# Keeping the low parts of the first half's weights in DRAM for reuse by the second half, with the hand-built preparation of the first weight unit

A Trainium2 kernel in Tile, reviewed for correctness before it was run.

## The reference

~~~python
import math
import jax, jax.numpy as jnp
from jax import lax
import numpy as np
D_MODEL = 1024
BATCH = 1
SEQ = 1024
DEPTH = 1
DEC_BATCH = 8
DEC_SEQ = 1
PAST_LEN = 8192
PAGE_SIZE = 128
D_CONV = D_MODEL
CONV_A_WIDTH = 31
D_SSM = D_MODEL
SSM_HEAD_DIM = 64
SSM_HEADS = D_SSM // SSM_HEAD_DIM
SSM_GROUPS = 2
D_STATE = 128
SSM_CONV_WIDTH = 4
SSM_CHUNK = 128
D_XBC = D_SSM + 2 * SSM_GROUPS * D_STATE
D_MIX = D_CONV + D_SSM
D_IN = 2 * D_CONV + D_SSM + D_XBC + SSM_HEADS
D_FF = 2816
FFN_RES_WEIGHT = 0.5
NORM_EPS = 1e-5
kernel_name = "hybrid_conformerconv_ssd_macaron_step"
def rms_norm(x, g):
    xf = x.astype(jnp.float32)
    y = xf * lax.rsqrt(jnp.mean(xf * xf, axis=-1, keepdims=True) + NORM_EPS)
    return (y * g.astype(jnp.float32)).astype(x.dtype)
def layer_norm(x, g, b):
    xf = x.astype(jnp.float32)
    mu = jnp.mean(xf, axis=-1, keepdims=True)
    xc = xf - mu
    var = jnp.mean(xc * xc, axis=-1, keepdims=True)
    y = xc * lax.rsqrt(var + NORM_EPS) * g.astype(jnp.float32) + b.astype(jnp.float32)
    return y.astype(x.dtype)
def grouped_rms_norm(y, g, n_groups):
    b, l, c = y.shape
    yg = y.reshape(b, l, n_groups, c // n_groups)
    yg = yg * lax.rsqrt(jnp.mean(yg * yg, axis=-1, keepdims=True) + NORM_EPS)
    return yg.reshape(b, l, c) * g.astype(jnp.float32)
def swiglu_ffn(x, w_gate, w_up, w_down):
    return (jax.nn.silu(x @ w_gate) * (x @ w_up)) @ w_down
def causal_dwconv(u, buf, w, bias):
    k_minus_1 = buf.shape[1]
    ext = jnp.concatenate([buf.astype(u.dtype), u], axis=1)
    y = lax.conv_general_dilated(
        ext, w[:, None, :].astype(u.dtype), window_strides=(1,), padding="VALID",
        dimension_numbers=("NWC", "WIO", "NWC"), feature_group_count=u.shape[-1])
    new_buf = ext[:, ext.shape[1] - k_minus_1:]
    return y + bias.astype(u.dtype), new_buf
def ssd_scan(x, dt, A, Bm, Cm, h0):
    b, l, H, P = x.shape
    G, N = Bm.shape[2], Bm.shape[3]
    R = H // G
    Q = min(SSM_CHUNK, l)
    pad = (-l) % Q
    if pad:
        padf = lambda a: jnp.pad(a, [(0, 0), (0, pad)] + [(0, 0)] * (a.ndim - 2))
        x, dt, Bm, Cm = padf(x), padf(dt), padf(Bm), padf(Cm)
    c = (l + pad) // Q
    X = (x * dt[..., None]).reshape(b, c, Q, G, R, P)
    a = (dt * A).reshape(b, c, Q, G, R)
    a_cs = jnp.cumsum(a, axis=2)
    Bc = Bm.reshape(b, c, Q, G, N)
    Cc = Cm.reshape(b, c, Q, G, N)
    seg = a_cs[:, :, :, None] - a_cs[:, :, None, :]
    causal = jnp.tril(jnp.ones((Q, Q), dtype=bool))[None, None, :, :, None, None]
    Lmat = jnp.exp(jnp.where(causal, seg, -jnp.inf))
    CB = jnp.einsum("bcign,bcjgn->bcijg", Cc, Bc)
    y_diag = jnp.einsum("bcijg,bcijgr,bcjgrp->bcigrp", CB, Lmat, X)
    decay_to_end = jnp.exp(a_cs[:, :, -1:] - a_cs)
    s_local = jnp.einsum("bcjgn,bcjgr,bcjgrp->bcgrpn", Bc, decay_to_end, X)
    chunk_decay = jnp.exp(a_cs[:, :, -1])
    def step(h, inp):
        s, d = inp
        return h * d[..., None, None] + s, h
    h_final, h_prev = lax.scan(step, h0.reshape(b, G, R, P, N),
                               (jnp.swapaxes(s_local, 0, 1), jnp.swapaxes(chunk_decay, 0, 1)))
    h_prev = jnp.swapaxes(h_prev, 0, 1)
    y_off = jnp.einsum("bcign,bcgrpn,bcigr->bcigrp", Cc, h_prev, jnp.exp(a_cs))
    y = (y_diag + y_off).reshape(b, c * Q, H, P)[:, :l]
    return y, h_final.reshape(b, H, P, N)
def decoder_layer(x, conv_a_buf, conv_b_buf, ssm_state, p):
    (ffn1_norm, ffn1_w_gate, ffn1_w_up, ffn1_w_down, mix_norm, w_in,
     conv_dw_w, conv_dw_b, conv_ln_g, conv_ln_b,
     ssm_conv_w, ssm_conv_b, ssm_dt_bias, ssm_a_log, ssm_d, ssm_norm,
     w_out, ffn2_norm, ffn2_w_gate, ffn2_w_up, ffn2_w_down) = p
    x = x + FFN_RES_WEIGHT * swiglu_ffn(rms_norm(x, ffn1_norm), ffn1_w_gate, ffn1_w_up, ffn1_w_down)
    h = rms_norm(x, mix_norm)
    bsz, l, _ = h.shape
    proj = h @ w_in
    cuts = [D_CONV, 2 * D_CONV, 2 * D_CONV + D_SSM, 2 * D_CONV + D_SSM + D_XBC]
    glu_a, glu_b, z, xbc, dt_raw = jnp.split(proj, cuts, axis=-1)
    u = glu_a * jax.nn.sigmoid(glu_b)
    ua, new_conv_a = causal_dwconv(u, conv_a_buf, conv_dw_w, conv_dw_b)
    ya = jax.nn.silu(layer_norm(ua, conv_ln_g, conv_ln_b))
    xbc_c, new_conv_b = causal_dwconv(xbc, conv_b_buf, ssm_conv_w, ssm_conv_b)
    xbc_c = jax.nn.silu(xbc_c).astype(jnp.float32)
    xs, Bm, Cm = jnp.split(xbc_c, [D_SSM, D_SSM + SSM_GROUPS * D_STATE], axis=-1)
    dt = jax.nn.softplus(dt_raw.astype(jnp.float32) + ssm_dt_bias.astype(jnp.float32))
    A = -jnp.exp(ssm_a_log.astype(jnp.float32))
    xs_h = xs.reshape(bsz, l, SSM_HEADS, SSM_HEAD_DIM)
    ys, new_ssm = ssd_scan(xs_h, dt, A,
                           Bm.reshape(bsz, l, SSM_GROUPS, D_STATE),
                           Cm.reshape(bsz, l, SSM_GROUPS, D_STATE),
                           ssm_state.astype(jnp.float32))
    ys = ys + ssm_d.astype(jnp.float32)[:, None] * xs_h
    ys = ys.reshape(bsz, l, D_SSM) * jax.nn.silu(z.astype(jnp.float32))
    ys = grouped_rms_norm(ys, ssm_norm, SSM_GROUPS).astype(x.dtype)
    x = x + jnp.concatenate([ya, ys], axis=-1) @ w_out
    x = x + FFN_RES_WEIGHT * swiglu_ffn(rms_norm(x, ffn2_norm), ffn2_w_gate, ffn2_w_up, ffn2_w_down)
    return x, new_conv_a, new_conv_b, new_ssm.astype(ssm_state.dtype)
def setup_inputs(seed: int = 0) -> dict:
    key = jax.random.key(seed)
    ks = jax.random.split(key, 32)
    f32 = jnp.float32
    L = DEPTH
    def nrm(k, shape, scale):
        return scale * jax.random.normal(k, shape, f32)
    def gain(k, shape):
        return 1.0 + 0.02 * jax.random.normal(k, shape, f32)
    dt0 = jnp.exp(jax.random.uniform(ks[0], (L, SSM_HEADS), f32, math.log(1e-3), math.log(1e-1)))
    dt_bias = dt0 + jnp.log(-jnp.expm1(-dt0))
    return {
        "x_prompt": nrm(ks[1], (BATCH, SEQ, D_MODEL), 1.0),
        "x_sample": nrm(ks[2], (DEC_BATCH, DEC_SEQ, D_MODEL), 1.0),
        "state_conv_a": nrm(ks[3], (L, DEC_BATCH, CONV_A_WIDTH - 1, D_CONV), 0.5),
        "state_conv_b": nrm(ks[4], (L, DEC_BATCH, SSM_CONV_WIDTH - 1, D_XBC), 0.5),
        "state_ssm": nrm(ks[5], (L, DEC_BATCH, SSM_HEADS, SSM_HEAD_DIM, D_STATE), 0.1),
        "ffn1_norm": gain(ks[6], (L, D_MODEL)),
        "ffn1_w_gate": nrm(ks[7], (L, D_MODEL, D_FF), D_MODEL ** -0.5),
        "ffn1_w_up": nrm(ks[8], (L, D_MODEL, D_FF), D_MODEL ** -0.5),
        "ffn1_w_down": nrm(ks[9], (L, D_FF, D_MODEL), D_FF ** -0.5),
        "mix_norm": gain(ks[10], (L, D_MODEL)),
        "w_in": nrm(ks[11], (L, D_MODEL, D_IN), D_MODEL ** -0.5),
        "conv_dw_w": nrm(ks[12], (L, CONV_A_WIDTH, D_CONV), CONV_A_WIDTH ** -0.5),
        "conv_dw_b": nrm(ks[13], (L, D_CONV), 0.02),
        "conv_ln_g": gain(ks[14], (L, D_CONV)),
        "conv_ln_b": nrm(ks[15], (L, D_CONV), 0.02),
        "ssm_conv_w": nrm(ks[16], (L, SSM_CONV_WIDTH, D_XBC), SSM_CONV_WIDTH ** -0.5),
        "ssm_conv_b": nrm(ks[17], (L, D_XBC), 0.02),
        "ssm_dt_bias": dt_bias,
        "ssm_a_log": jnp.log(jax.random.uniform(ks[18], (L, SSM_HEADS), f32, 1.0, 16.0)),
        "ssm_d": 1.0 + 0.1 * jax.random.normal(ks[19], (L, SSM_HEADS), f32),
        "ssm_norm": gain(ks[20], (L, D_SSM)),
        "w_out": nrm(ks[21], (L, D_MIX, D_MODEL), D_MIX ** -0.5),
        "ffn2_norm": gain(ks[22], (L, D_MODEL)),
        "ffn2_w_gate": nrm(ks[23], (L, D_MODEL, D_FF), D_MODEL ** -0.5),
        "ffn2_w_up": nrm(ks[24], (L, D_MODEL, D_FF), D_MODEL ** -0.5),
        "ffn2_w_down": nrm(ks[25], (L, D_FF, D_MODEL), D_FF ** -0.5),
        "final_norm": gain(ks[26], (D_MODEL,)),
    }
def reference(x_prompt, x_sample, state_conv_a, state_conv_b, state_ssm,
              ffn1_norm, ffn1_w_gate, ffn1_w_up, ffn1_w_down, mix_norm, w_in,
              conv_dw_w, conv_dw_b, conv_ln_g, conv_ln_b,
              ssm_conv_w, ssm_conv_b, ssm_dt_bias, ssm_a_log, ssm_d, ssm_norm,
              w_out, ffn2_norm, ffn2_w_gate, ffn2_w_up, ffn2_w_down, final_norm):
    layer_ws = (ffn1_norm, ffn1_w_gate, ffn1_w_up, ffn1_w_down, mix_norm, w_in,
                conv_dw_w, conv_dw_b, conv_ln_g, conv_ln_b,
                ssm_conv_w, ssm_conv_b, ssm_dt_bias, ssm_a_log, ssm_d, ssm_norm,
                w_out, ffn2_norm, ffn2_w_gate, ffn2_w_up, ffn2_w_down)
    bp = x_prompt.shape[0]
    yp, ysm = x_prompt, x_sample
    pa, pb, ps, sa, sb, ss = [], [], [], [], [], []
    for i in range(DEPTH):
        p = tuple(w[i] for w in layer_ws)
        zeros_a = jnp.zeros((bp, CONV_A_WIDTH - 1, D_CONV), yp.dtype)
        zeros_b = jnp.zeros((bp, SSM_CONV_WIDTH - 1, D_XBC), yp.dtype)
        zeros_s = jnp.zeros((bp, SSM_HEADS, SSM_HEAD_DIM, D_STATE), state_ssm.dtype)
        yp, na, nb, ns = decoder_layer(yp, zeros_a, zeros_b, zeros_s, p)
        pa.append(na); pb.append(nb); ps.append(ns)
        ysm, na, nb, ns = decoder_layer(ysm, state_conv_a[i], state_conv_b[i], state_ssm[i], p)
        sa.append(na); sb.append(nb); ss.append(ns)
    y_prompt = rms_norm(yp, final_norm)
    y_sample = rms_norm(ysm, final_norm)
    return (y_prompt, y_sample,
            jnp.stack(pa), jnp.stack(pb), jnp.stack(ps),
            jnp.stack(sa), jnp.stack(sb), jnp.stack(ss))
_first_inputs = setup_inputs
def setup_inputs(seed=0):
    import zlib
    import numpy as np
    out = dict(_first_inputs(seed))
    spreads = {}
    factors = {'ffn1_norm': 4.846,
     'conv_dw_b': 4.104,
     'conv_ln_g': 7.382,
     'conv_ln_b': 8.0,
     'ssm_norm': 5.263,
     'ffn2_norm': 8.0,
     'final_norm': 2.799}
    for name, (base, spread) in spreads.items():
        noise = np.random.default_rng([zlib.crc32(name.encode()), seed]).standard_normal(out[name].shape)
        drawn = base * np.exp(spread * noise) if base else spread * noise
        out[name] = __import__('jax').numpy.asarray(drawn.astype(out[name].dtype))
    for name, factor in factors.items():
        out[name] = (out[name] * factor).astype(out[name].dtype)
    return out
_narrow_inputs = setup_inputs
def setup_inputs(seed=0):
    out = dict(_narrow_inputs(seed))
    wider = {'conv_ln_g': 6.3, 'conv_ln_b': 5.89, 'ssm_norm': 6.24, 'final_norm': 3.12}
    for name, times in wider.items():
        mean = out[name].mean()
        out[name] = (mean + times * (out[name] - mean)).astype(out[name].dtype)
    return out
_drawn_inputs = setup_inputs
def setup_inputs(seed=0):
    import zlib
    import numpy as np
    out = dict(_drawn_inputs(seed))
    spreads = {}
    factors = {}
    for name, (base, spread) in spreads.items():
        noise = np.random.default_rng([zlib.crc32(name.encode()), seed]).standard_normal(out[name].shape)
        drawn = base * np.exp(spread * noise) if base else spread * noise
        out[name] = __import__('jax').numpy.asarray(drawn.astype(out[name].dtype))
    for name, factor in factors.items():
        out[name] = (out[name] * factor).astype(out[name].dtype)
    return out
~~~

## The kernel before

This version produced NaN or inf:

~~~text
NonfiniteError: lgu_100 has 131072 nan elements, 100%
~~~

Parts that the change does not touch are left out, as marked.

~~~python
import numpy as np
import concourse.bass as bass
import concourse.tile as tile
from concourse import mybir
F32 = mybir.dt.float32
F32R = mybir.dt.float32r
I32 = mybir.dt.int32
AF = mybir.ActivationFunctionType
ALU = mybir.AluOpType
P = 128
D_ = 1024
KT = 8
FF = 2816
NFT = FF // P
NS = 8
HEADS = 16
HD = 64
WA = 31
WB = 4
EPS = 1e-5
NPR = 512
NTOK = (NPR + NS, NPR)
BLOCKS = (((0, 260), (260, 260)), ((0, 512),))
GROUPS = (6, 5, 5, 6)
# ... lines 25 to 28 left out
SLOT = 552
NORMED = (0, 4, 1, 5, 2, 6, 3, 7)
NCH = 4
_V = {}
# ... lines 33 to 41 left out
NV = _o
class State:
    pass
class Unit:
    def __init__(self, src, cols, go, post, ready, own=False, fill=None, free=None):
        self.src, self.cols, self.go, self.post, self.ready = src, cols, go, post, ready
        self.own, self.fill, self.free = own, fill, free
        self.summed, self.keep, self.low = False, None, []
        self.rings = 1 if fill else 2 * (src is not None and not own)
def named(x):
# ... lines 52 to 153 left out
def body(tc, xt0, xt1, vec, tri, eye, hexp, wgu1, wgu2,
# ... lines 155 to 157 left out
    PS = bass.MemoryType.PSUM
    cons = tc.alloc_tile_pool(name="cons", bufs=1)
    wp = tc.alloc_tile_pool(name="wp", bufs=3)
    sp = tc.alloc_tile_pool(name="sp", bufs=SLOTS)
    rp = tc.alloc_tile_pool(name="rp", bufs=2)
    tp = tc.alloc_tile_pool(name="tp", bufs=2)
    pm = tc.alloc_tile_pool(name="pm", bufs=4, space=PS)
    px = tc.alloc_tile_pool(name="px", bufs=4, space=PS)
    dr = tc.alloc_tile_pool(name="dr", bufs=1, space=bass.MemoryType.DRAM)
    clk = Clock()
    V = Eng(clk, nc.vector, cost_v, 0.12, AHEAD_V)
    S = Eng(clk, nc.scalar, CostS(), 0.05, AHEAD_S)
    T = Eng(clk, nc.tensor, cost_t, 0.0, 0.0)
    D = Queue(clk, nc.sync, cost_d, 0.0, 0.0)
    A = Queue(clk, nc.scalar, cost_d, 0.0, 0.0)
    B = Queue(clk, nc.gpsimd, cost_d, 0.0, 0.0)
    G = nc.gpsimd
    uid = [0]
    def store(out, in_):
        clk.defer(D, [in_], out, lambda: D.dma_start(out=out, in_=in_))
    def need(eng, *tiles, banks=0):
        return eng, [named(t) for t in tiles], banks
    def slot(n=SLOT, dt=F32, nm="s"):
        uid[0] += 1
        t = sp.tile([P, SLOT], dt, tag="slot", name=f"{nm}{uid[0]}")
        return t[:, :n]
    def tiny(n, nm="t", dt=F32, bufs=None):
        uid[0] += 1
        return tp.tile([P, n], dt, tag=f"tiny{nm}", name=f"{nm}{uid[0]}", bufs=bufs)
    banks = [[0.0, None] for _ in range(4)]
    def aux():
        uid[0] += 1
        t = px.tile([P, 512], F32, tag="aux", name=f"aux{uid[0]}")
# ... lines 191 to 198 left out
    def bank():
        uid[0] += 1
        t = pm.tile([P, 512], F32, tag="mm", name=f"mm{uid[0]}")
# ... lines 202 to 214 left out
    vc = cons.tile([P, NV], F32, name="vc")
# ... lines 216 to 219 left out
    triu = cons.tile([P, P], F32, name="triu")
    ident = cons.tile([P, P], F32, name="ident")
    ones = cons.tile([P, P], F32, name="ones")
    V.memset(ones, 1.0)
    wdt_raw = cons.tile([P, KT * HEADS], F32, name="wdt_raw")
    wdt_hl = cons.tile([P, KT, 2, HEADS], F32R, name="wdt_hl")
    aneg = cons.tile([P, HEADS], F32, name="aneg")
    dummy = cons.tile([P, 1], F32, name="dummy")
    sext = cons.tile([P, WB, 12, NS], F32, name="sext")
# ... lines 229 to 241 left out
    uctx = cons.tile([P, KT, WA - 1], F32, name="uctx")
    xctx = cons.tile([P, 12, WB - 1], F32, name="xctx")
    hst = [cons.tile([P, 512], F32, name=f"hst{g}") for g in range(2)]
    xsp = [dr.tile([KT, P, NTOK[h]], F32, name=f"xsp{h}") for h in range(2)]
    nsp = [dr.tile([KT, P, NTOK[h]], F32, name=f"nsp{h}") for h in range(2)]
    xsp2 = [dr.tile([KT, P, NTOK[h]], F32, name=f"xsp2{h}") for h in range(2)]
    lwin = dr.tile([36, P, 1024], F32, name="lwin")
    lgu = dr.tile([NFT, P, 2, 1024], F32, name="lgu")
    lwd = dr.tile([KT, P, FF], F32, name="lwd")
    zsp = [dr.tile([KT, P, NTOK[h]], F32, name=f"zsp{h}") for h in range(2)]
    acsd = [dr.tile([NCH, HEADS, P], F32, name=f"acsd{h}") for h in range(2)]
    bcd = dr.tile([4, NS, P], F32, name="bcd")
# ... lines 254 to 319 left out
    def add_sq(acc, t, first):
# ... lines 321 to 325 left out
        clk.defer(V, [q], acc, lambda: V.tensor_tensor(out=acc, in0=acc, in1=q, op=ALU.add))
    def rms_task(st, h, gname, spill=None, keep=None):
        rs = slot(NTOK[h], nm="rs")
        yield from rstd_task(st.acc, NTOK[h], D_, rs)
        yield from norm_task(st, h, gname, rs, spill, keep)
    def norm_task(st, h, gname, rs, spill=None, keep=None, src=None):
        n = NTOK[h]
        if src:
# ... lines 334 to 336 left out
        for k in range(KT + 1):
# ... lines 338 to 340 left out
            if k < KT:
# ... lines 342 to 344 left out
                if spill:
                    store(spill[k], st.x[k][:, :n])
                if keep:
                    store(keep[k], t)
                st.x[k] = None
            if last is not None:
# ... lines 351 to 353 left out
        st.hn = hn
        if keep:
            st.hn7 = hn
    def sums(up, dn, h, tt):
# ... lines 358 to 428 left out
    def ffn_units(h, st, wgu, wd, late_norm=False, rows=None, last=None, plain=None, hold=1, groups=GROUPS, low=False):
# ... lines 430 to 435 left out
        def shared(u, f, j):
            if low and h == 0:
                u.keep = lgu[f][:, j]
            elif low:
                c = slice(512 * (j == 1 and f >= GROUPS1A[0]), 1024)
# ... lines 441 to 474 left out
        def down(gi, d):
# ... lines 476 to 497 left out
            if low and h == 0:
                u.keep = lwd[d][:, f0 * P:(f0 + nf) * P]
            elif low:
                u.low = [(slice(0, nf * P), lwd[d][:, f0 * P:(f0 + nf) * P])]
# ... lines 502 to 520 left out
        def seven(f):
# ... lines 522 to 590 left out
            def unit(j, pb, new=False):
                src = {1: wgu[f][:, 0, :], 5: wgu[f][:, 1, :]}.get(j)
                v = Unit(src, 1024, prod(j, pb, new), lambda: post(j), lambda: st.tt is not None, fill=fill(j))
                if low and j in (1, 2, 4):
                    at = lgu[f][:, int(j == 4), 512 * (j > 1):512 * (j > 1) + 512]
                    if h == 0:
                        v.keep = at
                    else:
                        v.low = [(slice(0, 512), at)]
# ... lines 600 to 655 left out
    def win_units(h, st, mx):
# ... lines 657 to 660 left out
        def mmul(m, post):
# ... lines 662 to 665 left out
            if h == 0:
                u.keep = lwin[m]
            else:
                u.low = [(slice(0, 1024), lwin[m])]
            return u
        def glu(i):
# ... lines 672 to 675 left out
            def post_a():
# ... lines 677 to 686 left out
                else:
                    store(ca_p[i], u[:, NPR:NPR + WA - 1])
                mx.u.append(u)
            return [mmul(KT + i, post_b), mmul(i, post_a)]
# ... lines 691 to 705 left out
        def xbc(i):
            def post():
# ... lines 708 to 718 left out
                else:
                    store(cb_p[i], r[:, NPR:NPR + WB - 1])
                run.add([taps(i, r)], True)
            return mmul(24 + i, post)
        def taps(i, r):
# ... lines 724 to 744 left out
            if h == 0 and i == 11:
                store(cb_s, sext[:, 1:])
        def zu(i):
            def post():
                z = slot(n, nm="z")
                for q, o in each(cur.pop(16 + i), h, z):
                    S.activation(out=o, in_=q, func=AF.Silu)
                store(zsp[h][i], z)
                mx.z += 1
                if i == KT - 1:
# ... lines 755 to 764 left out
    def wout_units(h, st, mx, out=None):
        n = NTOK[h]
        cur = {}
        def unit(d, j):
# ... lines 769 to 773 left out
            def post():
                for q, o in each(cur["p"], h, st.x[d]):
                    V.tensor_tensor(out=o, in0=q, in1=o, op=ALU.add)
                if j:
# ... lines 778 to 780 left out
                    if out is not None:
                        store(out[d], st.x[d])
                        st.x[d] = None
                if d == KT - 1:
# ... lines 785 to 790 left out
    def dt_steps(h, mx):
# ... lines 792 to 841 left out
        W = NCH * HEADS
# ... lines 843 to 848 left out
        S.activation(out=acsT[:W], in_=ps[:W, :P], func=AF.Copy)
        store(acsd[h].rearrange("c h t -> (c h) t"), acsT[:W])
        mx.cd = tiny(W, "cd", bufs=1)
        S.activation(out=mx.cd, in_=ps[:, P:P + W], func=AF.Copy)
# ... lines 853 to 866 left out
    def ssd_steps(h, mx):
        def loads(k):
# ... lines 869 to 872 left out
            for q in range(2):
                t = rp.tile([P, 4, P], F32, tag="acsb", name=f"acsb{h}{k}{q}")
# ... lines 875 to 877 left out
            if h or c:
                ee = rp.tile([P, 4, P], F32, tag="ee", name=f"ee{h}{k}")
# ... lines 880 to 884 left out
        def chunk(k):
# ... lines 886 to 908 left out
            for q in range(2):
                L = slot(512, nm="L")
# ... lines 911 to 977 left out
            if h == 1 and c == NCH - 1:
                store(st_p[:, g * 512:(g + 1) * 512], hst[g])
        loads(0)
        for k in range(2 * NCH):
            yield from chunk(k)
    def sample_steps(mx):
# ... lines 984 to 1006 left out
        drop(pb)
        store(bcd.rearrange("j b n -> b j n"), bc[:NS].rearrange("b (j n) -> b j n", j=4))
        yield need(T, dT, *heads, banks=1)
        ps = aux()
# ... lines 1011 to 1041 left out
        for i, (g, bh, t) in enumerate(todo):
# ... lines 1043 to 1056 left out
            V.tensor_tensor(out=s, in0=s, in1=w, op=ALU.add)
            store(st_s[:, t, bh * 4:bh * 4 + 4], b3(s))
            yield need(V, s, Cb)
            V.tensor_tensor(out=w, in0=s, in1=Cb, op=ALU.mult)
# ... lines 1061 to 1067 left out
    def conv_steps(h, mx):
        n = NTOK[h]
        mx.ya = []
        for i0 in range(0, KT, 2):
# ... lines 1072 to 1093 left out
            for i, ext in zip((i0, i0 + 1), exts):
                yield need(S, ext)
                S.activation(out=ext[:, WA - 1, :], in_=mx.u[i][:, NPR + WA - 1:NPR + WA - 1 + NS], func=AF.Copy)
                store(ca_s[i], ext[:, 1:])
            mx.u[i0] = mx.u[i0 + 1] = u = None
            prs = []
# ... lines 1100 to 1157 left out
    def gate_steps(h, mx):
        n = NTOK[h]
        def zload(t):
            z = rp.tile([P, 520], F32, tag="zr", name=f"zr{h}{t}")[:, :n]
# ... lines 1162 to 1218 left out
    def final_task(st, acc, yt, c, n, direct=False):
# ... lines 1220 to 1228 left out
        for k in range(KT):
# ... lines 1230 to 1234 left out
            else:
                store(yt[k][:, c:c + n], o)
    class Runner:
        def __init__(self):
            self.tasks = []
            self.first = []
        def add(self, gens, urgent=False):
            (self.first if urgent else self.tasks).extend([None, g] for g in gens)
        def one(self, tol):
            for tasks in (self.first, self.tasks):
                for tk in tasks:
                    q = tk[0]
                    if callable(q) and not q():
                        continue
                    if isinstance(q, tuple) and not (clk.can(q[0], q[1], T.t, tol) and spare(q[2], T.t)):
                        continue
                    try:
                        tk[0] = next(tk[1])
                    except StopIteration:
                        tasks.remove(tk)
                    return True
            return False
        def step(self):
            clk.pump(T.t)
            while self.one(0.0) or self.one(TOL):
                clk.pump(T.t)
        def until(self, ready):
            tries = 0
            while not ready():
                self.step()
                T.t += 0.1
                tries += 1
                assert tries < 10000, (self.first, self.tasks)
    raws_used, parts_used = [], dict(hi=[], lo=[])
    def weights(i):
        u = units[i]
        raw = wp.tile([P, 1024], F32, tag="raw", name=f"wr{i}", bufs=RAWS)
        if len(raws_used) >= RAWS:
            old = raws_used.pop(0)
            clk.reuse(raw, old)
        raws_used.append(raw)
        D.dma_start(out=raw[:, :u.cols], in_=u.src)
        return raw
    def parts(i, raw):
        u = units[i]
        if u.fill:
            a = u.fill(raw)
            w = ring("hi" if halves[0] % 2 else "lo", f"ww{i}")
            halves[0] += 1
            hi, lo = w[:, :512], w[:, 512:]
            def through():
                if u.free:
                    clk.settle([named(t) for t in u.free], None)
                    held[0] -= 2
            def first():
                S.activation(out=hi, in_=a, func=AF.Copy)
                if u.low:
                    through()
            def rest():
                V.tensor_tensor(out=lo, in0=a, in1=hi.bitcast(F32), op=ALU.subtract)
                through()
            clk.defer(S, [a], hi, first)
            if u.low:
                B.dma_start(out=lo.bitcast(F32), in_=u.low[0][1])
                return hi, lo
            clk.defer(V, [a, hi], lo, rest)
            if u.keep is not None:
                store(u.keep, lo.bitcast(F32))
            return hi, lo
        if raw is None:
            return None
        cols = u.cols
        if u.own:
            hi, lo = slot(cols, F32R, "wh"), slot(cols, F32R, "wl")
        else:
            hi, lo = ring("hi", f"wh{i}"), ring("lo", f"wl{i}")
        S.activation(out=hi[:, :cols], in_=raw[:, :cols], func=AF.Copy)
        if u.summed:
            S.activation(out=lo[:, :cols], in_=raw[:, :cols], func=AF.Copy, scale=-1.0)
            B.dma_start(out=lo[:, :cols].bitcast(F32), in_=raw[:, :cols], accum_op=ALU.add)
            held[0] -= 1
        for c, src in u.low:
            B.dma_start(out=lo[:, c].bitcast(F32), in_=src)
        made = sum(c.stop - c.start for c, _ in u.low)
        if made == cols:
            held[0] -= 1
        def last():
            c = slice(0, cols - made)
            V.tensor_tensor(out=lo[:, c], in0=raw[:, c], in1=hi[:, c].bitcast(F32), op=ALU.subtract)
            held[0] -= 1
        if not u.summed and made < cols:
            clk.defer(V, [raw, hi], lo, last)
        if u.keep is not None:
            store(u.keep, lo[:, :cols].bitcast(F32))
        return hi, lo
    halves, held = [0], [2]
    def ring(tag, nm):
        t = wp.tile([P, 1024], F32R, tag=tag, name=nm)
        if len(parts_used[tag]) >= 3:
            old = parts_used[tag].pop(0)
            clk.settle([], named(old))
            clk.reuse(t, old)
        parts_used[tag].append(t)
        return t
    sa, sb = State(), State()
    sa.ffns = sb.ffns = 0
    sa.tt = sb.tt = sb.hn = None
    mx = [State(), State()]
    for m in mx:
        m.u, m.xs, m.xn, m.z, m.dtT = [], [None] * 12, 0, 0, None
        m.dt_done = m.ssd_done = m.sample_done = m.gate_done = m.ya_ready = m.ys_ready = m.room = False
    run = Runner()
    def act(fn):
        return ("act", fn)
    f1a = ffn_units(0, sa, wgu1, wd1, late_norm=True, plain=GROUPS1A[0], hold=2, groups=GROUPS1A, low=True)
    f1b = ffn_units(1, sb, wgu1, wd1, rows=xt1, plain=PLAIN1B, hold=2, groups=GROUPS1B, low=True)
    plain_b, seven_b = sb.plain_end, sb.seven_end
    end_a = sa.seven_end
    f2a = ffn_units(0, sa, wgu2, wd2, rows=xsp2[0], plain=PLAIN2A, hold=2, groups=GROUPS2A)
    f2b = ffn_units(1, sb, wgu2, wd2, rows=xsp2[1], plain=PLAIN2B, groups=GROUPS7,
                    last=lambda c, m: run.add([final_task(sb, sb.acc, yt1, c, m)]))
    def stat(st, h):
        def go():
            st.rs = slot(NTOK[h], nm="rs")
            yield from rstd_task(st.acc, NTOK[h], D_, st.rs)
        return act(lambda: run.add([go()]))
    def room(h):
        mx[h].room = True
    def start_norm(st, h, g):
        return act(lambda: run.add([rms_task(st, h, g, spill=xsp[h])], True))
    def first_stat_b():
        def load(k):
            t = slot(NTOK[1], nm="x")
            D.dma_start(out=t, in_=xt1[k])
            return t
        def go():
            acc = slot(NTOK[1], nm="acc")
            for k in range(KT):
                t = load(k)
                yield need(S, t)
                add_sq(acc, t, k == 0)
                del t
            sb.rs = slot(NTOK[1], nm="rs")
            yield from rstd_task(acc, NTOK[1], D_, sb.rs)
        run.add([go()])
    def first_norm_b():
        sb.x = []
        for k in range(KT):
            t = slot(NTOK[1], nm="x")
            D.dma_start(out=t, in_=xt1[k])
            sb.x.append(t)
        run.add([norm_task(sb, 1, "ffn1_norm", sb.rs, keep=nsp[1])], True)
    woa, wob = [wout_units(h, st, mx[h], xsp2[h]) for h, st in enumerate((sa, sb))]
    ua, ub = win_units(0, sa, mx[0]), win_units(1, sb, mx[1])
    prog = f1a[:STAT_B] + [act(first_stat_b)] + f1a[STAT_B:end_a] + [act(first_norm_b)] + f1a[end_a:]
    prog += [start_norm(sa, 0, "mix_norm")] + f1b[:LEAD]
    prog += [act(lambda: run.add(mix_tasks(0, mx[0])))] + ua + f1b[LEAD:plain_b]
    prog += [act(lambda: room(0))] + woa[:KT] + [act(lambda: run.add([sums7(sb, 1, nsp[1])], True))] + woa[KT:]
    prog += [stat(sa, 0)] + f1b[plain_b:seven_b]
    prog += [act(lambda: run.add([norm_task(sa, 0, "ffn2_norm", sa.rs, keep=nsp[0], src=xsp2[0])], True))]
    prog += f1b[seven_b:] + [start_norm(sb, 1, "mix_norm")] + f2a[:LEAD]
    prog += [act(lambda: run.add(mix_tasks(1, mx[1])))] + ub + f2a[LEAD:sa.plain_end]
    prog += [act(lambda: room(1))] + wob[:KT] + [act(lambda: run.add([sums7(sa, 0, nsp[0])], True))] + wob[KT:]
    prog += [stat(sb, 1)] + f2a[sa.plain_end:sa.seven_end]
    prog += [act(lambda: run.add([norm7(sb, 1, "ffn2_norm", sb.rs, xsp2[1], True)], True))] + f2a[sa.seven_end:]
    prog += f2b[:FINAL_A] + [act(lambda: run.add([final_task(sa, sa.acc, yt0, 0, NTOK[0])]))] + f2b[FINAL_A:]
    units = [u for u in prog if isinstance(u, Unit)]
    for u in ua:
        u.summed = u.src is not None
    with tc.manual_schedule():
        n = NTOK[0]
        sa.acc, sa.x, sa.hn = slot(n, nm="acc"), [slot(n, nm="x") for _ in range(KT)], []
        sa.rs = slot(n, nm="rs")
        sa.late = True
        raw = wp.tile([P, 1024], F32, tag="raw", name="wr0", bufs=RAWS)
        hi = wp.tile([P, 1024], F32R, tag="hi", name="wh0")
        lo = wp.tile([P, 1024], F32R, tag="lo", name="wl0")
        raws_used.append(raw)
        parts_used["hi"].append(hi)
        parts_used["lo"].append(lo)
        S.activation(out=dummy, in_=ones[:, :1], func=AF.Copy)
        for k in range(KT):
            D.dma_start(out=sa.x[k], in_=xt0[k])
            if k < 2:
                D.dma_start(out=raw[:, k * 512:(k + 1) * 512], in_=units[0].src[:, k * 512:(k + 1) * 512])
            if k == 4:
                raws = {1: weights(1)}
        raws[2] = weights(2)
        loaded = 2
        D.dma_start(out=ident, in_=eye)
        D.dma_start(out=vc[:, 32:], in_=vec[:, 32:])
        for k in range(KT):
            sa.hn.append(split_scaled(sa.x[k], 0, vv("ffn1_norm", k)))
            if k < 2:
                c = slice(k * 512, (k + 1) * 512)
                S.activation(out=hi[:, c], in_=raw[:, c], func=AF.Copy)
                V.tensor_tensor(out=lo[:, c], in0=raw[:, c], in1=hi[:, c].bitcast(F32), op=ALU.subtract)
            if k > 1:
                clk.settle([named(sa.acc)], None)
                add_sq(sa.acc, sa.x[k - 2], k == 2)
        ws = {0: (hi, lo), 1: parts(1, raws.pop(1))}
        for k in (KT - 2, KT - 1):
            add_sq(sa.acc, sa.x[k], False)
        clk.settle([named(ws[1][1])], None)
        clk.settle([named(sa.acc)], None)
        def first_norm():
            yield from rstd_task(sa.acc, n, D_, sa.rs)
            sa.late = False
            yield from constants()
            yield from norm7(sa, 0, "ffn1_norm", sa.rs)
        run.add([first_norm()], True)
        i, made = 0, 1
        for u in prog:
            if isinstance(u, tuple):
                u[1]()
                continue
            if ws[i] is not None:
                clk.settle([named(ws[i][1])], None)
            while True:
                j = loaded + 1
                while j < len(units) and units[j].src is None:
                    j += 1
                if j < len(units) and held[0] < (RAWS if units[j].fill else RAWS - 1):
                    raws[j], loaded = weights(j), j
                    held[0] += 1
                    continue
                j = made + 1
                if j < len(units) and j <= i + 6 and (j <= loaded or units[j].src is None) and (
                        sum(v.rings for v in units[i:j + 1]) <= 6):
                    ws[j], made = parts(j, raws.pop(j, None)), j
                    continue
                break
            run.until(u.ready)
            if i == 2:
                u.go(ws.pop(i), True)
                run.until(lambda: not sa.late)
                for v in units[:2]:
                    v.post()
                for q in u.post():
                    drop(q)
            else:
                u.go(ws.pop(i))
                if i > 2:
                    u.post()
            i += 1
        rest = final_task(sb, sb.acc, yt1, TAIL, NTOK[1] - TAIL, direct=True)
        for _ in range(3):
            next(rest)
        run.until(lambda: not run.tasks and not run.first)
        clk.settle([named(yt1)], None)
        for _ in rest:
            pass
        while clk.late:
            clk.emit(clk.late.pop(0))
    for p_ in (dr, px, pm, tp, rp, sp, wp, cons):
        p_.release()
SLOTS = 70
LEAD = 4
STAT_B = 80
FINAL_A = 24
PLAIN1B = 16
PLAIN2A = 10
PLAIN2B = 2
RAWS = 4
TAIL = 256
CHUNK = 1
AHEAD_V = 1.3
AHEAD_S = 1.3
LATENCY = 0.2
TOL = 0.1
MARGIN = 1.2
def prep(inputs):
    f = {k: np.asarray(v) for k, v in inputs.items()}
    g = {k: (v[0] if v.shape[0] == 1 and k not in ("x_prompt", "final_norm") else v) for k, v in f.items()}
    xp = g["x_prompt"][0]
    xs = g["x_sample"][:, 0]
    def tT(a):
        return np.ascontiguousarray(a.T.reshape(-1, P, a.shape[0]))
    d = {}
    d["xt0"] = tT(np.concatenate([xp[:NPR], xs], 0))
    d["xt1"] = tT(xp[NPR:])
    def cols(v):
        return v.reshape(-1, P).T
    parts = [cols(g[n]) for n in ("ffn1_norm", "mix_norm", "ffn2_norm", "final_norm")]
    parts.append(g["conv_dw_w"].T.reshape(KT, P, WA).transpose(1, 0, 2).reshape(P, -1))
    parts += [cols(g[n]) for n in ("conv_dw_b", "conv_ln_g", "conv_ln_b")]
    parts.append(g["ssm_conv_w"].T.reshape(12, P, WB).transpose(1, 0, 2).reshape(P, -1))
    parts += [cols(g["ssm_conv_b"]), cols(g["ssm_norm"]), cols(np.repeat(g["ssm_d"], HD))]
    parts += [np.broadcast_to(g["ssm_dt_bias"], (P, HEADS)), np.broadcast_to(g["ssm_a_log"], (P, HEADS))]
    d["vec"] = np.ascontiguousarray(np.concatenate(parts, 1))
    d["tri"] = np.triu(np.ones((P, P), np.float32))
    d["hexp"] = np.repeat(np.eye(HEADS, dtype=np.float32), HD, 1)
    d["eye"] = np.eye(P, dtype=np.float32)
    def ktile(w):
        K, M = w.shape
        return np.ascontiguousarray(w.reshape(K // P, P, M // P, P).transpose(2, 1, 0, 3).reshape(M // P, P, K))
    for i in (1, 2):
        gt = ktile(g[f"ffn{i}_w_gate"])
        up = ktile(g[f"ffn{i}_w_up"])
        d[f"wgu{i}"] = np.ascontiguousarray(np.stack([gt, up], 2))
        d[f"wd{i}"] = ktile(g[f"ffn{i}_w_down"])
    d["win"] = ktile(g["w_in"][:, :36 * P])
    wdt = g["w_in"][:, 36 * P:]
    d["wdt"] = np.ascontiguousarray(wdt.reshape(KT, P, HEADS).transpose(1, 0, 2).reshape(P, -1))
    d["wout"] = ktile(g["w_out"]).reshape(KT, P, 2, 1024)
    d["sca"] = np.ascontiguousarray(g["state_conv_a"].transpose(2, 1, 0).reshape(KT, P, WA - 1, NS))
    d["scb"] = np.ascontiguousarray(g["state_conv_b"].transpose(2, 1, 0).reshape(12, P, WB - 1, NS).transpose(1, 2, 0, 3))
    d["sst"] = np.ascontiguousarray(g["state_ssm"].reshape(NS, KT, P, P).transpose(2, 1, 0, 3))
    return d
OUTS = {
    "yt0": (KT, P, NTOK[0]), "yt1": (KT, P, NTOK[1]),
    "ca_p": (KT, P, WA - 1), "cb_p": (12, P, WB - 1), "st_p": (P, 1024),
    "ca_s": (KT, P, WA - 1, NS), "cb_s": (P, WB - 1, 12, NS), "st_s": (P, KT, NS, P),
}
def post(r):
    y0 = r["yt0"].reshape(D_, -1).T
    y1 = r["yt1"].reshape(D_, -1).T
    c = np.ascontiguousarray
    return (
        c(np.concatenate([y0[:NPR], y1], 0)[None]),
        c(y0[NPR:][:, None, :]),
        c(r["ca_p"].reshape(D_, WA - 1).T[None, None]),
        c(r["cb_p"].reshape(-1, WB - 1).T[None, None]),
        c(r["st_p"].T.reshape(HEADS, HD, P)[None, None]),
        c(r["ca_s"].reshape(D_, WA - 1, NS).transpose(2, 1, 0)[None]),
        c(r["cb_s"].transpose(3, 1, 2, 0).reshape(NS, WB - 1, -1)[None]),
        c(r["st_s"].transpose(2, 1, 0, 3).reshape(NS, HEADS, HD, P)[None]),
    )
def kernel(**inputs):
    import concourse.bacc as _bacc
    from concourse.bass_utils import run_bass_kernel_spmd as _run
    nc = _bacc.Bacc("TRN2", target_bir_lowering=False, num_devices=1, dynamic_dma_scratch_size=1024)
    arrays = {k: np.ascontiguousarray(v) for k, v in prep(inputs).items()}
    args = {}
    for k, a in arrays.items():
        args[k] = nc.dram_tensor(k, a.shape, mybir.dt.from_np(a.dtype), kind="ExternalInput").ap()
    for k, s in OUTS.items():
        args[k] = nc.dram_tensor(k, s, F32, kind="ExternalOutput").ap()
    with tile.TileContext(nc) as tc:
        body(tc, **args)
    r = _run(nc, [arrays], core_ids=[0])
    return post({k: np.array(r.results[0][k]) for k in OUTS})
~~~

## The change

Each fp32 weight tile is split into a rounded high part and a residual low part. The first token half computes the low parts on chip and stores them to DRAM tiles `lgu`, `lwd` and `lwin`, so that the second half can load them by DMA instead of recomputing them. Unit 0 is split by hand in the prologue, outside `parts`. The change gives it the same store of its low part that `parts` gives every other kept unit.

~~~diff
--- before.py
+++ after.py
@@ -1431,8 +1431,9 @@
                 V.tensor_tensor(out=lo[:, c], in0=raw[:, c], in1=hi[:, c].bitcast(F32), op=ALU.subtract)
             if k > 1:
                 clk.settle([named(sa.acc)], None)
                 add_sq(sa.acc, sa.x[k - 2], k == 2)
+        store(units[0].keep, lo.bitcast(F32))
         ws = {0: (hi, lo), 1: parts(1, raws.pop(1))}
         for k in (KT - 2, KT - 1):
             add_sq(sa.acc, sa.x[k], False)
         clk.settle([named(ws[1][1])], None)
~~~

## The check

The check is the build for the chip, then a run in the instruction-level simulator with its race detector on. The run must end, and the outputs must be finite and agree with the reference within bounds. The ways it can end:

A. it passes
B. a data race: two accesses to the same memory (SBUF, PSUM or DRAM) that nothing orders, a PSUM bank conflict among them
C. a semaphore race: a wait that different increments can meet, or an increment or clear that is not ordered with a wait and can change what the wait sees
D. deadlock or hang: instructions wait on each other for ever, whether the build finds the cycle, the simulator stops, or the run times out
E. NaN or inf turns up in an output or on the way
F. wrong values: finite, but they differ from the reference by more than the check allows
G. a read of memory that was never written or still holds another tile's data, or an access out of bounds
H. the build refuses the kernel: no space, an operand or instruction that the hardware rules do not allow, or a check of the builder such as low-precision accumulation
I. the chip stops the program with an error

## The review, before the run

**The earlier failure.** The message names a read of 131072 elements, which is 128 × 1024, all NaN. The first reader of `lgu` is the first unit of `f1b`. It loads `lgu[0][:, 0]` through `for c, src in u.low: B.dma_start(...)`. The writer should be `f1a[0]`, but `ws = {0: (hi, lo), 1: parts(1, ...)}` builds unit 0 by hand, so the `store(u.keep, ...)` inside `parts` never ran for it. Units 1 and 2 do pass through `parts`, so unit 0 is the only unit skipped.

**The new store.**
- `lo` is [128, 1024] F32R viewed as F32, and `keep` is `lgu[f][:, j]`, which is [128, 1024] F32. Shapes and dtypes agree, so the sync queue does no cast.
- Both 512-column halves of `lo` are written at k = 0 and k = 1 of the prologue loop, by direct `V.tensor_tensor` calls before the store is queued. The store therefore reads complete data.
- The stored value is `raw - hi`, the same expression as in `last()`.

**Lifetime of `lo`.** `wl0` is in `parts_used["lo"]`. When the ring comes round, `clk.settle([], named(old))` should emit pending users of the old tile before the new tile's first write. Every other kept ring tile relies on the same path. The deferred closure only names `lo`'s tile and the DRAM slice.

**Store before load.** The load in `f1b` comes a whole FFN pass later, after many pumps and after the ring has recycled `wl0`. The store is thus emitted first, and the framework tracks the DRAM tile dependency. The Trainium skill's "DMA: Bandwidth & Descriptors" says only a completion semaphore orders dependent DMAs. The framework supplies that wait.

**Deadlock.** A store on the sync queue waits for a vector write. That write depends on a scalar copy and a raw load issued earlier on the same queue. There is no cycle, and no slot is added.

**Could another `lgu` region be unwritten?**
- Plain rows f < `GROUPS1A[0]` store both j in full.
- Seven-product rows store gate 0:512 (j = 1), gate 512:1024 (j = 2) and up 512:1024 (j = 4). Up 0:512 is never written.
- The plain reader skips exactly that quarter with `slice(512 * (j == 1 and f >= GROUPS1A[0]), 1024)`, and `last()` computes columns `0:cols - made`.
- The seven-product reader uses the same `at` slices as the writer.

**`lwd` and `lwin`.** Down units store each group's `f0*P:(f0+nf)*P`. All 22 column tiles are covered if the groups sum to 22, whatever split `GROUPS1B` uses. `lwin` gets all 36 m: 0–15 from glu, 16–23 from z and 24–35 from xbc. The summed path builds `lo` from `-hi` plus an accumulating DMA of `raw` before its store.

**Raw accounting.** A fully loaded low part drops `held` at once, and its only raw reader is the `S.activation` already emitted. A partial one drops it in `last()`. A seven-product low unit calls `through()` inside `first()`. No raw slot is visibly released ahead of a reader.

**Numerics.** The second half gets the same low bits it would have computed from the same `wgu1`, `wd1` and `win`. Norm gains are applied to the activations, so the stored parts carry no half-specific scaling.

**Least trust.** Everything after the old stop is the weakest ground. The low loads of `f1b`, the seven-product low path and the `ub` loads lie past the point where the previous run ended. Part of their code, including `Clock`, `fill` and the group constants, is not shown. Calling `.bitcast` on a whole tile rather than a slice is a smaller doubt. DRAM tiles here take `.rearrange` directly, so tiles appear to carry view methods.

Chances: A 72%, B 3%, C 1%, D 4%, E 7%, F 5%, G 4%, H 3%, I 1%.

Forecast: A

## The result

The version passed the check.

## Why

**The missing writer.** The earlier run stopped with `lgu_100 has 131072 nan elements, 100%`. That count is 128 × 1024, the size of one slice `lgu[f][:, j]`. The prologue splits unit 0 by hand, and `ws = {0: (hi, lo), 1: parts(1, raws.pop(1))}` takes it past `parts`. The only general path for a kept weight, `store(u.keep, ...)`, is inside `parts`. In `shared`, unit 0 still gets `u.keep = lgu[f][:, j]`, and the second half reads the same slice through `u.low`. One slice had a reader and no writer.

The diff adds one line, `store(units[0].keep, lo.bitcast(F32))`, and the version passes. These two runs decide the cause. The message does not name the slice; that it was unit 0's follows from the one-line fix.

**Data is complete when stored.** The line stands after the loop `for k in range(KT)`. Both halves of `lo` are written there under `if k < 2`, with `c = slice(k * 512, (k + 1) * 512)`. Placed inside the loop after k = 0, the deferred store could have been emitted before the other 512 columns were written. That variant was not run.

**The right value.** The second half's `hi` comes from a scalar copy of the same `wgu1` slice. The stored residual is `raw - hi`, as in `last()`. Storing `hi` would have given finite but wrong products; not run.

**`lo` outlives its store.** `store` only defers the copy on queue `D`. `wl0` is entered in `parts_used["lo"]`, so when the ring reuses its place, `ring` calls `clk.settle([], named(old))` and then `clk.reuse(t, old)`. This is the path on which every other kept ring tile depends. The body of `Clock` is left out, so the passing run, not a printed line, shows that the deferred copy is emitted in time; whether `settle` or an earlier pump emits it is not shown.

**Store before load.** The low load is issued directly by `B.dma_start(out=lo[:, c].bitcast(F32), in_=src)`, not deferred. The store must therefore be emitted first in code order. For unit 0 the reader is in `f1b`, after all of `f1a` in `prog`, long after the ring has turned over. Once the order in code is right, Tile supplies the wait for a DRAM tile.

**The other slices.** For `f >= GROUPS1A[0]` the seven-product units store gate 0:512, gate 512:1024 and up 512:1024. The plain reader skips up 0:512 through `slice(512 * (j == 1 and f >= GROUPS1A[0]), 1024)`, and `last()` computes columns `0:cols - made` itself. Dropping the factor `512 * (...)` would have loaded 512 columns that nobody wrote; not run.

**Not settled.** The constants `GROUPS1A` and `GROUPS1B`, the function `fill` and the class `Clock` are left out. The coverage of `lwd` and the seven-product values rest on the pass. The margin against the error bound is not shown.

## On a chip

A simulator pass leaves open whether the scalar engine's copy into F32R rounds on the chip as the simulator has it, and whether timing there matches the kernel's own cost clock; nothing shown measures either. The DRAM round trip from the sync queue's store to the gpsimd queue's load holds on a chip only through a full completion wait, as the Trainium skill's "DMA: Bandwidth & Descriptors" states; the code leaves that wait to Tile.

## The review in hindsight

The review was right. The deciding step was matching 131072 to 128 × 1024 and then asking which kept unit never reaches `parts`: "`ws = {0: (hi, lo), 1: parts(1, ...)}` builds unit 0 by hand, so the `store(u.keep, ...)` inside `parts` never ran for it". It then looked for a second unwritten region, and found that the reader's slice skips exactly the quarter that the seven-product units never store. That closed one way for the NaN to reappear elsewhere in `lgu`.

Two steps were inferred rather than read. The statement that `clk.settle([], named(old))` "should emit pending users" rests on a class left out above. The coverage of `lwd` was made conditional on the groups summing to 22. The review marked the left-out code as its weakest ground, which was fair. The passing run is consistent with both.

## What to carry to other kernels

When results of a first pass are kept in DRAM for a second, list every producer, including items that a prologue prepares by hand outside the common function; the run before this change failed on one such item. Compare the size in a NaN report with the slices of the buffer, since it can show how much was left unwritten. After adding the missing write, match the remaining writer slices against reader slices, and check that a deferred store is emitted before its source is reused and before the direct load that reads it.
